# A change to a kernel

A Trainium2 kernel in Tile. Each change is traced through the code before it is run; then its result is given, and at the end why.

## The inputs

From the reference program:

~~~python
D_MODEL = 2048
BATCH = 1
SEQ = 512
DEPTH = 1
GRID_W = 64
CTX_LEN = 256
D_MIX = D_MODEL
D_S5 = D_MIX // 2
D_CONV = D_MIX - D_S5
S5_GROUP = 16
S5_GROUPS = D_S5 // S5_GROUP
S5_STATE = 64
N_DIR = 2
CONV_WIDTH = 3
D_IN = 2 * D_S5 + 4 * D_CONV
DEEPNORM_ALPHA = (2.0 * DEPTH) ** 0.25
DEEPNORM_BETA = (8.0 * DEPTH) ** -0.25
LN_EPS = 1e-6
DT_MIN = 1e-3
DT_MAX = 1e-1
kernel_name = 'hybrid_s5_shortconv_deepnorm_dit'
_drawn_inputs = setup_inputs
def setup_inputs(seed: int = 0) -> dict:
    key = jax.random.key(seed)
    ks = jax.random.split(key, 24)
    f32 = jnp.float32
    def nrm(k, shape, s):
        return s * jax.random.normal(k, shape, f32)
    s5_a = (DEPTH, N_DIR, S5_GROUPS, S5_STATE)
    s5_b = (DEPTH, N_DIR, S5_GROUPS, S5_STATE, S5_GROUP)
    s5_c = (DEPTH, N_DIR, S5_GROUPS, S5_GROUP, S5_STATE)
    n_idx = jnp.arange(S5_STATE, dtype=f32)
    return {
        'x': nrm(ks[0], (BATCH, SEQ, D_MODEL), 1.0),
        'c': nrm(ks[1], (BATCH, D_MODEL), 1.0),
        'ctx': nrm(ks[2], (BATCH, CTX_LEN, D_MODEL), 1.0),
        'c_ctx': nrm(ks[3], (D_MODEL,), 1.0),
        'w_ada': nrm(ks[4], (DEPTH, D_MODEL, 3 * D_MODEL), 0.5 * D_MODEL ** -0.5),
        'b_ada': nrm(ks[5], (DEPTH, 3 * D_MODEL), 0.02),
        'w_in': nrm(ks[6], (DEPTH, D_MODEL, D_IN), D_MODEL ** -0.5),
        's5_a_re': -0.5 + nrm(ks[7], s5_a, 0.01),
        's5_a_im': math.pi * n_idx + nrm(ks[8], s5_a, 0.01),
        's5_log_dt': jax.random.uniform(ks[9], (DEPTH, N_DIR, S5_GROUPS), f32,
                                        math.log(DT_MIN), math.log(DT_MAX)),
        's5_b_re': nrm(ks[10], s5_b, (2 * S5_GROUP) ** -0.5),
        's5_b_im': nrm(ks[11], s5_b, (2 * S5_GROUP) ** -0.5),
        's5_c_re': nrm(ks[12], s5_c, S5_STATE ** -0.5),
        's5_c_im': nrm(ks[13], s5_c, S5_STATE ** -0.5),
        's5_d': nrm(ks[14], (DEPTH, D_S5), 1.0),
        'w_glu': nrm(ks[15], (DEPTH, D_S5, D_S5), D_S5 ** -0.5),
        'b_glu': nrm(ks[16], (DEPTH, D_S5), 0.02),
        'conv_w': nrm(ks[17], (DEPTH, CONV_WIDTH, D_CONV), CONV_WIDTH ** -0.5),
        'conv_b': nrm(ks[18], (DEPTH, D_CONV), 0.02),
        'w_out': nrm(ks[19], (DEPTH, D_MIX, D_MODEL), DEEPNORM_BETA * D_MIX ** -0.5),
        'ln_g': 1.0 + nrm(ks[20], (DEPTH, D_MODEL), 0.02),
        'ln_b': nrm(ks[21], (DEPTH, D_MODEL), 0.02),
    }
def setup_inputs(seed=0):
    import zlib
    import numpy as np
    out = dict(_drawn_inputs(seed))
    spreads = {}
    factors = {'ctx': 64.0,
     'c_ctx': 64.0,
     'b_ada': 6.986,
     's5_a_re': 64.0,
     's5_a_im': 64.0,
     's5_log_dt': 64.0,
     's5_b_re': 64.0,
     's5_b_im': 64.0,
     's5_c_re': 64.0,
     's5_c_im': 64.0,
     'w_glu': 6.407,
     'b_glu': 64.0,
     'conv_b': 32.255,
     'ln_g': 8.265,
     'ln_b': 7.949}
    for name, (base, spread) in spreads.items():
        noise = np.random.default_rng([zlib.crc32(name.encode()), seed]).standard_normal(out[name].shape)
        drawn = base * np.exp(spread * noise) if base else spread * noise
        out[name] = __import__('jax').numpy.asarray(drawn.astype(out[name].dtype))
    for name, factor in factors.items():
        out[name] = (out[name] * factor).astype(out[name].dtype)
    return out
~~~

## The kernel

This version passes the check below. Parts that the changes do not touch are left out, as marked.

~~~python
import math
from contextlib import ExitStack
import concourse.bass as bass
import concourse.tile as tile
from concourse import mybir
from concourse._compat import with_exitstack
F32 = mybir.dt.float32
F32R = mybir.dt.float32r
I32 = mybir.dt.int32
AF = mybir.ActivationFunctionType
OP = mybir.AluOpType
P = 128
D = 2048
KT = 16
SEQ = 512
CTX = 256
L = 8
NCH = 64
NCX = 32
NU = NCH + NCX
NG = 64
H = 16
ALPHA = 2.0 ** 0.25
EPS = 1e-6
MAGIC = 12582912.0
class _Clock:
    def __init__(self):
        self.t = {"pe": 0.0, "dve": 0.0, "act": 0.0, "pool": 0.0, "sp": 0.0}
        self.hw = self.floor = self.bw = 0.0
        self.last = None
        self.wr, self.rd, self.who = {}, {}, {}
    @staticmethod
    def key(x):
        return getattr(x, "tensor", x).name
    def ready(self, *xs):
        return max(self.wr.get(self.key(x), 0.0) for x in xs)
    def free(self, x):
        k = self.key(x)
        return max(self.wr.get(k, 0.0), self.rd.get(k, 0.0))
class _Pool:
    def __init__(self, cm, clock):
        self._cm, self._c, self._rings, self._all = cm, clock, {}, []
    def __enter__(self):
        self._p = self._cm.__enter__()
        self._floor = self._c.floor
        return self
    def __exit__(self, *a):
        if a[0] is None:
            self._c.floor = max([self._c.floor] + [self._c.free(t) for t in self._all])
        return self._cm.__exit__(*a)
    def tile(self, shape, dt, name, tag=None, bufs=1):
        t = self._p.tile(shape, dt, name=name, tag=tag or name, bufs=bufs)
        ring = self._rings.setdefault(tag or name, [])
        ring.append(t)
        self._all.append(t)
        self._c.rd[self._c.key(t)] = self._c.free(ring.pop(0)) if len(ring) > bufs else self._floor
        return t
class _Timed:
    def __init__(self, engine, name, clock):
        self._e, self._n, self._c = engine, name, clock
# ... lines 61 to 77 left out
    def __getattr__(self, what):
        f = getattr(self._e, what)
        def call(*a, **k):
# ... lines 81 to 97 left out
            else:
                if e == "dve" and any(c.key(x) == c.last for x in ins):
                    start += 0.12
                end = start + self.cost(what, a)
# ... lines 102 to 119 left out
):
# ... lines 121 to 123 left out
    ve, ac = _Timed(nc.vector, "dve", clk), _Timed(nc.scalar, "act", clk)
    pe, gp, sp = _Timed(nc.tensor, "pe", clk), _Timed(nc.gpsimd, "pool", clk), _Timed(nc.sync, "sp", clk)
    def pool(**k):
        return _Pool(tc.tile_pool(**k), clk)
    base = ctx.enter_context(pool(name="base", bufs=1))
    dram = ctx.enter_context(tc.tile_pool(name="dram", bufs=1, space=bass.MemoryType.DRAM))
# ... lines 130 to 132 left out
    def spill(nm, shape):
        return [dram.tile(shape, F32, name=f"{nm}{i}") for i in range(8)]
# ... lines 135 to 139 left out
    def slot(name, dt=F32):
        return base.tile([P, SEQ], dt, name=name, tag="hk", bufs=32)
    def cslot(name, dt=F32):
        return hcp.tile([P, CTX], dt, name=name, tag="hc", bufs=32)
    ident = base.tile([P, P], F32, name="ident")
    ones = base.tile([P, P], F32, name="ones")
    cs = base.tile([P, KT, 32], F32, name="cs")
    ss = base.tile([P, KT, 2, 2], F32, name="ss")
    bss = base.tile([P, KT, 2], F32, name="bss")
    cvw = base.tile([P, 8, 3], F32, name="cvw")
    cvb = base.tile([P, 8], F32, name="cvb")
    bgl = base.tile([P, 8], F32, name="bgl")
    def tt(out, a, b, op, e=None):
        (e or ve).tensor_tensor(out, a, b, op=op)
    LA, SA = 7, 2
    raws, his = {}, {}
    items = []
    def pair():
        return [base.tile([P, 512], F32R, name=nm, tag=nm, bufs=3) for nm in ("whi", "wlo")]
    def add(src, consume, alloc=pair):
        items.append((src, consume, alloc))
    st = {"load": 0, "split": 0, "pos": 0}
    def load():
        j = st["load"]
        r = base.tile([P, 512], F32, name="raw", tag="raw", bufs=5)
        sp.dma_start(r, items[j][0])
        raws[j] = r
        st["load"] += 1
    def ahead(i):
        while st["load"] < min(i + LA + 1, len(items)) or st["split"] < min(i + SA + 1, len(items)):
            if st["split"] < min(i + SA + 1, st["load"]):
                j = st["split"]
                hi, lo = items[j][2]()
                r = raws.pop(j)
                ac.activation(hi, r, AF.Copy)
                tt(lo, r, hi.bitcast(F32), OP.subtract)
                his[j] = (hi, lo)
                st["split"] += 1
            else:
                load()
    gens, pend = [], []
    def later(t, fn):
        pend.append((t + 0.5, fn))
    def bg(slack=2.0):
        while True:
# ... lines 185 to 190 left out
            for g in list(gens):
                if ck["dve"] >= ck["pe"] + slack:
                    return
                try:
                    if next(g) != "stall":
                        moved = True
                        break
# ... lines 198 to 203 left out
    def until(cond):
        while not cond():
            yield "stall"
    def drain():
        while gens or pend:
            ck["pe"] += 0.5
            bg()
    def need(cond):
        while not cond():
            ck["pe"] += 0.5
            bg()
    def run_items(upto, idle=False):
        while st["pos"] < upto and (gens or pend or not idle):
            i = st["pos"]
            ahead(i)
            items[i][1](*his.pop(i))
            st["pos"] += 1
            bg()
    PW = prm.tile([P, 2, L, NG], F32, name="PW")
    MW = prm.tile([P, 2, 2, NG], F32, name="MW")
    MC = prm.tile([P, 2, 2, NG], F32, name="MC")
    MT = [prm.tile([P, 2, 2, NG], F32, name=f"MT{i}") for i in range(5)]
    dsk = prm.tile([P, 8, 2], F32, name="dsk")
    lam = prm.tile([P, 3, NG], F32, name="lam")
    eye16 = prm.tile([P, H], F32, name="eye16")
    def make_m(m, z):
        ve.tensor_copy(m[:, 0, 0], z[:, 0])
        ve.tensor_copy(m[:, 0, 1], z[:, 0])
        ve.tensor_copy(m[:, 1, 0], z[:, 1])
        ve.tensor_scalar(m[:, 1, 1], z[:, 1], -1.0, None, op0=OP.mult)
    def bc(ap, n):
        return ap.unsqueeze(1).to_broadcast([ap.shape[0], n] + list(ap.shape[1:]))
    def cmul(o, m, z, tmp):
        tt(tmp, m, bc(z, 2), OP.mult)
        tt(o, tmp[:, 0], tmp[:, 1, ::-1], OP.add)
    def s5_params(hp):
        ve.tensor_copy(eye16, ident[:, 0:H])
        for j in range(1, 4):
            tt(eye16, eye16, ident[:, 32 * j:32 * j + H], OP.add)
        are, aim, ldt = lam[:, 0], lam[:, 1], lam[:, 2]
        n = 0
        def tmp():
            nonlocal n
            n += 1
            return hp.tile([P, NG], F32, name=f"pt{n}", tag="pt", bufs=22)
        def ts(o, a, s1, s2, o1, o2=None):
            if o2 is None:
                ve.tensor_scalar(o, a, s1, None, op0=o1)
            else:
                ve.tensor_scalar(o, a, s1, s2, op0=o1, op1=o2)
        def stt(o, a, s, b, o1, o2):
            ve.scalar_tensor_tensor(o, a, s, b, op0=o1, op1=o2)
        def rnd(o, a, mul, off):
            ts(o, a, mul, off, OP.mult, OP.add)
            ts(o, o, MAGIC, None, OP.add)
            ts(o, o, MAGIC, None, OP.subtract)
        def exp(o, v):
            xc, k, r, y, m = tmp(), tmp(), tmp(), tmp(), tmp()
            ki = hp.tile([P, NG], I32, name=f"ki{n}", tag="ki", bufs=2)
            ts(xc, v, -87.0, 88.0, OP.max, OP.min)
            rnd(k, xc, 1.44269504088896341, 0.0)
            yield 0
            stt(r, k, -0.693359375, xc, OP.mult, OP.add)
            stt(r, k, 2.12194440e-4, r, OP.mult, OP.add)
            ts(y, r, 1.9875691500e-4, None, OP.mult)
            for cf in (1.3981999507e-3, 8.3334519073e-3, 4.1665795894e-2, 1.6666665459e-1, 0.5, 1.0):
                stt(y, y, cf, r, OP.add, OP.mult)
                yield 0
            ts(y, y, 1.0, None, OP.add)
            ts(k, k, 127.0, 8388608.0, OP.add, OP.mult)
            ve.tensor_copy(ki, k)
            tt(y, y, ki.bitcast(F32), OP.mult)
            ts(m, v, -87.0, None, OP.is_ge)
            tt(o, y, m, OP.mult)
        yield from until(lambda: st["pos"] > 18)
        dt, e, th = tmp(), tmp(), tmp()
        yield from exp(dt, ldt)
        yield 0
        tt(th, are, dt, OP.mult)
        yield from exp(e, th)
        yield 0
        tt(th, aim, dt, OP.mult)
        k, r, z, s, c = tmp(), tmp(), tmp(), tmp(), tmp()
        rnd(k, th, 0.636619772367581343, 0.0)
        stt(r, k, -1.5703125, th, OP.mult, OP.add)
        stt(r, k, -4.837512969970703125e-4, r, OP.mult, OP.add)
        stt(r, k, -7.54978995489188e-8, r, OP.mult, OP.add)
        tt(z, r, r, OP.mult)
        ts(s, z, -1.9515295891e-4, 8.3321608736e-3, OP.mult, OP.add)
        tt(s, s, z, OP.mult)
        stt(s, s, -1.6666654611e-1, z, OP.add, OP.mult)
        tt(s, s, r, OP.mult)
        tt(s, s, r, OP.add)
        ts(c, z, 2.443315711809948e-5, -1.388731625493765e-3, OP.mult, OP.add)
        tt(c, c, z, OP.mult)
        stt(c, c, 4.166664568298827e-2, z, OP.add, OP.mult)
        stt(c, c, -0.5, z, OP.add, OP.mult)
        ts(c, c, 1.0, None, OP.add)
        yield 0
        k2, k4, m1, m2, m3, sn, cn = (tmp() for _ in range(7))
        rnd(k2, k, 0.5, -0.25)
        stt(m1, k2, -2.0, k, OP.mult, OP.add)
        rnd(k4, k2, 0.5, -0.25)
        stt(m2, k4, -2.0, k2, OP.mult, OP.add)
        tt(m3, m1, m2, OP.mult)
        stt(m3, m3, -2.0, m1, OP.mult, OP.add)
        tt(m3, m3, m2, OP.add)
        ts(m2, m2, -2.0, 1.0, OP.mult, OP.add)
        ts(m3, m3, -2.0, 1.0, OP.mult, OP.add)
        ts(k2, m1, -1.0, 1.0, OP.mult, OP.add)
        tt(sn, s, k2, OP.mult)
        tt(k4, c, m1, OP.mult)
        tt(sn, sn, k4, OP.add)
        tt(cn, c, k2, OP.mult)
        tt(k4, s, m1, OP.mult)
        tt(cn, cn, k4, OP.add)
        tt(sn, sn, m2, OP.mult)
        tt(cn, cn, m3, OP.mult)
        yield 0
        pw = [hp.tile([P, 2, NG], F32, name=f"pw{i}", tag="pw", bufs=3) for i in range(3)]
        t4 = hp.tile([P, 2, 2, NG], F32, name="pt4")
        a1 = hp.tile([P, 2, NG], F32, name="a1")
        cf = hp.tile([P, 2, NG], F32, name="cf")
        tt(a1[:, 0], e, cn, OP.mult)
        tt(a1[:, 1], e, sn, OP.mult)
        M1 = hp.tile([P, 2, 2, NG], F32, name="M1")
        make_m(M1, a1)
        nr, dn, u1, u2 = tmp(), tmp(), tmp(), tmp()
        ts(nr, a1[:, 0], -1.0, None, OP.add)
        tt(dn, are, are, OP.mult)
        tt(u1, aim, aim, OP.mult)
        tt(dn, dn, u1, OP.add)
        ve.reciprocal(dn, dn)
        tt(u1, nr, are, OP.mult)
        tt(u2, a1[:, 1], aim, OP.mult)
        tt(u1, u1, u2, OP.add)
        tt(cf[:, 0], u1, dn, OP.mult)
        tt(u1, a1[:, 1], are, OP.mult)
        tt(u2, nr, aim, OP.mult)
        tt(u1, u1, u2, OP.subtract)
        tt(cf[:, 1], u1, dn, OP.mult)
        make_m(MC, cf)
        yield 0
        cmul(pw[2], M1, cf, t4)
        make_m(MW, pw[2])
        yield 0
        cur = pw[0]
        ve.memset(cur[:, 0], 1.0)
        ve.memset(cur[:, 1], 0.0)
        for i in range(8):
            gp.tensor_copy(PW[0:64, :, 7 - i, :], cur[0:64])
            gp.tensor_copy(PW[64:128, :, i, :], cur[64:128])
            if i == 0:
                cur = a1
            else:
                nx = pw[1 + i % 2]
                cmul(nx, M1, cur, t4)
                cur = nx
            yield 0
        for i in range(5):
            make_m(MT[i], cur)
            if i < 4:
                nx = pw[1 + i % 2]
                cmul(nx, MT[i], cur, t4)
                cur = nx
            yield 0
    def head():
        with pool(name="head", bufs=1) as hp, \
                pool(name="hps", bufs=1, space=bass.MemoryType.PSUM) as ps:
            c2 = hp.tile([P, KT, 2], F32, name="c2")
            sp.dma_start(c2, c2_in)
            jp = hp.tile([P, P], I32, name="jp")
            gp.iota(jp, pattern=[[1, P]], base=0, channel_multiplier=-1)
            ve.tensor_scalar(ident, jp, 0.0, None, op0=OP.is_equal)
            gp.memset(ones, 1.0)
            gp.memset(cs, 0.0)
            ac.activation(cs[:, :, 0:2], c2, AF.Silu)
            xt = {}
            def load_x(q):
                t = hp.tile([P, D], F32, name="xt", tag="wa", bufs=7)
                if q == 0:
                    for f in range(4):
                        sp.dma_start(t[:, f * 512:(f + 1) * 512], x_in[0:P, f * 512:(f + 1) * 512])
                    xt[q] = t
                    return
                sp.dma_start(t, x_in[q * P:(q + 1) * P] if q < 4 else ctx_in[(q - 4) * P:(q - 3) * P])
                xt[q] = t
            def load_ada(k, hf):
                t = hp.tile([P, D], F32, name="wa", tag="wa", bufs=7)
                (ac if k + hf == 0 else gp).dma_start(t, wada_ss[k, hf])
                return t.rearrange("p (k c) -> p k c", k=8)
            epst = hp.tile([P, 1], F32, name="epst")
            ve.memset(epst, EPS)
            ev = 0
            order = [(k, hf) for k in range(KT) for hf in range(2)]
            wa = {}
            nload = 0
            def ada_ahead(n):
                nonlocal nload
                while nload < min(n, len(order)):
                    wa[order[nload]] = load_ada(*order[nload])
                    nload += 1
            for q in range(6):
                load_x(q)
            acc = [ps.tile([P, 512], F32, name=f"acc{i}") for i in range(6)]
            aps = ps.tile([P, 512], F32, name="aps")
            cps = ps.tile([P, 512], F32, name="cps")
            for k in range(KT):
                if k < 14:
                    xl[k], xc[k] = slot("xl"), cslot("xc")
                else:
                    xl[k] = hp.tile([P, SEQ], F32, name=f"xl{k}")
                    xc[k] = hp.tile([P, CTX], F32, name=f"xc{k}")
            sts, rss = {}, {}
            def stats(q):
                stt = hp.tile([P, 4, 6], F32, name="bst", tag="bst", bufs=2)
                mv = hp.tile([P, 2], F32, name="mv", tag="mv", bufs=3)
                for f in range(4):
                    ve.bn_stats(stt[:, f], xt[q][:, f * 512:(f + 1) * 512])
                    yield
                ve.bn_aggr(mv, stt)
                sts[q] = mv
                rss[q] = rstd_a(hp, mv[:, 1:2], epst)
                yield
            def norm(q):
                t = xt[q]
                yield from rstd_b(rss[q], sts[q][:, 1:2])
                ve.tensor_scalar(t, t, sts[q][:, 0:1], rss[q][:, 3:4], op0=OP.subtract, op1=OP.mult)
            def turn(q):
                t = xt[q]
                for k4 in range(4):
                    b = acc[(4 * q + k4) % 6]
                    for k in range(4):
                        kk = k4 * 4 + k
                        pe.transpose(b[:, k * P:(k + 1) * P], t[:, kk * P:(kk + 1) * P], ident)
                    for k in range(4):
                        kk = k4 * 4 + k
                        dst = xl[kk][:, q * P:(q + 1) * P] if q < 4 else xc[kk][:, (q - 4) * P:(q - 3) * P]
                        ac.activation(dst, b[:, k * P:(k + 1) * P], AF.Copy)
            def ada(k, hf):
                w = wa.pop((k, hf))
                for j in range(8):
                    pe.matmul(aps[32 * (j % 4):32 * (j % 4) + 32, 0:256], cs[:, hf * 8 + j], w[:, j],
                              start=hf == 0 and j < 4, stop=hf == 1 and j > 3)
                ada_ahead(2 * k + hf + 8)
            def do_k(k, whi, wlo, ms):
                lh, ll, ch, cl = hhi[k], hlo[k], chi[k], clo[k]
                for m in ms:
                    wh, wl = whi[:, m * P:(m + 1) * P], wlo[:, m * P:(m + 1) * P]
                    la = acc[m]
                    ca = acc[4 + m // 2][:, (m % 2) * 256:(m % 2) * 256 + 256]
                    for n_, (w, a, b) in enumerate(((wh, lh, ch), (wh, ll, cl), (wl, lh, ch))):
                        first, last = k == 0 and n_ == 0, k == KT - 1 and n_ == 2
                        pe.matmul(la, w, a, start=first, stop=last)
                        pe.matmul(ca, w, b, start=first and m % 2 == 0, stop=last and m % 2 == 1,
                                  skip_group_check=True)
            hbox["do_k"] = do_k
            def combine(k):
                part = hp.tile([P, 256], F32, name="part", tag="part", bufs=2)
                ac.activation(part, aps[:, 0:256], AF.Copy)
                yield
                for f in range(2):
                    pe.transpose(cps[:, f * P:(f + 1) * P], part[:, f * P:(f + 1) * P], ident)
                s = ss[:, k]
                p4 = cps[:, 0:256].rearrange("p (f j m) -> p f m j", f=2, j=4)[:, :, 0:2]
                ve.tensor_reduce(s, p4, op=OP.add, axis=mybir.AxisListType.X)
                tt(s, s, bss[:, k].unsqueeze(2).to_broadcast([P, 2, 2]), OP.add)
                ve.tensor_scalar(s[:, 1], s[:, 1], 1.0, None, op0=OP.add)
                yield
            def modulate(k):
                hhi[k], hlo[k] = slot("hhi", F32R), slot("hlo", F32R)
                chi[k], clo[k] = cslot("chi", F32R), cslot("clo", F32R)
                for m, x, hi, lo in ((0, xl, hhi, hlo), (1, xc, chi, clo)):
                    sh, sc = ss[:, k, 0, m:m + 1], ss[:, k, 1, m:m + 1]
                    ac.activation(hi[k], x[k], AF.Identity, scale=sc, bias=sh)
                    ve.tensor_scalar(x[k], x[k], sc, sh, op0=OP.mult, op1=OP.add)
                    tt(lo[k], x[k], hi[k].bitcast(F32), OP.subtract)
            for _ in stats(0):
                pass
            ada_ahead(1)
            for q in range(6):
                todo = [norm(q)] + ([stats(q + 1)] if q < 5 else [])
                if q == 0:
                    for _ in todo.pop(0):
                        pass
                while todo:
                    for g in list(todo):
                        try:
                            next(g)
                        except StopIteration:
                            todo.remove(g)
                if q == 0:
                    ada_ahead(4)
                    sp.dma_start(bss, b_ss)
                    sp.dma_start(cvw, cv_w)
                    sp.dma_start(cvb, cv_b)
                    sp.dma_start(bgl, b_glu)
                    sp.dma_start(lam, lam_in)
                    sp.dma_start(dsk, dsk_in)
                if q == 5:
                    ada(0, 0)
                    ada(0, 1)
                    c = combine(0)
                    next(c)
                turn(q)
                if q == 2:
                    for _ in range(4):
                        load()
            halves = [(k, ms) for k in range(KT) for ms in ((0, 1), (2, 3))]
            pos = 0
            def half():
                nonlocal pos
                k, ms = halves[pos]
                ahead(k)
                do_k(k, *his[k], ms)
                pos += 1
                if ms[0] == 2:
                    his.pop(k)
                    st["pos"] += 1
                bg()
            for k in range(KT):
                if k > 0:
                    ada(k, 0)
                    if k > 1:
                        half()
                    ada(k, 1)
                    c = combine(k)
                    next(c)
                if k > 1:
                    half()
                if k == 0:
                    ahead(0)
                next(c)
                modulate(k)
            while pos < len(halves):
                half()
            drain()
            for m in range(4):
                put_u(m, acc[m], acc[4 + m // 2][:, (m % 2) * 256:(m % 2) * 256 + 256],
                      hp.tile([P, D], F32, name="ut", tag="wa", bufs=7))
    def rstd_a(pool, var, epst):
        sd = pool.tile([P, 4], F32, name="sd", tag="sd", bufs=3)
        ac.activation(sd[:, 0:1], var, AF.Sqrt, bias=epst)
        return sd
    def rstd_b(sd, var):
        ve.reciprocal(sd[:, 1:2], sd[:, 0:1])
        yield
        ve.tensor_scalar(sd[:, 2:3], var, EPS, sd[:, 1:2], op0=OP.add, op1=OP.mult)
        yield
        tt(sd[:, 2:3], sd[:, 2:3], sd[:, 1:2], OP.mult)
        yield
        ve.tensor_scalar(sd[:, 2:3], sd[:, 2:3], -0.5, 1.5, op0=OP.mult, op1=OP.add)
        yield
        tt(sd[:, 3:4], sd[:, 2:3], sd[:, 1:2], OP.mult)
        yield
    def put_u(m, lat, cx, t):
        t = t[:, :L * NU].rearrange("p (s c) -> p s c", s=L)
        ac.activation(t[:, :, 0:NCH], lat.rearrange("p (s c) -> p s c", s=L), AF.Copy)
        ve.tensor_copy(t[:, :, NCH:NU], cx.rearrange("p (s c) -> p s c", s=L))
        ac.dma_start(Ud[m].rearrange("s p c -> p s c"), t)
    hbox, OB = {}, {}
    for k in range(KT):
        add(w_u[k], None)
    for m in range(4, 8):
        box = {}
        for pc in range(4):
            def f(whi, wlo, m=m, pc=pc, box=box):
                if pc == 0:
                    box["l"], box["c"] = bank(), bank()
                mm3(box["l"], whi, wlo, pc * 4, 4, hhi, hlo, KT)
                mm3(box["c"][:, :CTX], whi, wlo, pc * 4, 4, chi, clo, KT)
                if pc == 3:
                    put_u(m, box["l"], box["c"][:, :CTX], cvp.tile([P, L * NU], F32, name="ut", tag="cvs"))
            add(w_m[m - 4, pc], f)
    def conv_items(i, idx):
        box = {}
        def fin(w, ps):
            if w == 0:
                v = cvp.tile([P, 512], F32, name="cvv", tag="cvv", bufs=2)
                ac.activation(v, ps, AF.Copy)
                box["v"] = v
            elif w == 1:
                s = cvp.tile([P, L * NU], F32, name="cvs", tag="cvs")[:, 0:640].rearrange("p (b c) -> p b c", c=NCH)
                box["s"] = s
                tt(s[:, 1:9], ps.rearrange("p (s c) -> p s c", s=L), box["v"].rearrange("p (s c) -> p s c", s=L), OP.mult)
                b0 = s[:, 0].rearrange("p (r c) -> p r c", c=8)
                b9 = s[:, 9].rearrange("p (r c) -> p r c", c=8)
                b1 = s[:, 1].rearrange("p (r c) -> p r c", c=8)
                b8 = s[:, 8].rearrange("p (r c) -> p r c", c=8)
                gp.memset(b0[:, :, 0:1], 0.0)
                gp.memset(b9[:, :, 7:8], 0.0)
                gp.tensor_copy(b0[:, :, 1:8], b8[:, :, 0:7])
                gp.tensor_copy(b9[:, :, 0:7], b1[:, :, 1:8])
                cv = cvp.tile([P, 512], F32, name="cvt", tag="cvt", bufs=2)
                box["cv"] = cv
                c3 = cv.rearrange("p (s c) -> p s c", s=L)
                ac.activation(c3, s[:, 1:9], AF.Identity, scale=cvw[:, i, 1:2], bias=cvb[:, i:i + 1])
                ve.scalar_tensor_tensor(c3, s[:, 0:8], cvw[:, i, 0:1], c3, op0=OP.mult, op1=OP.add)
                ve.scalar_tensor_tensor(c3, s[:, 2:10], cvw[:, i, 2:3], c3, op0=OP.mult, op1=OP.add)
            elif w == 2:
                tt(box["cv"], ps, box["cv"], OP.mult)
            else:
                z = cvp.tile([P, 512], F32, name="cvv", tag="cvv", bufs=2)
                ac.activation(z, ps, AF.Silu)
                cv = box["cv"]
                tt(cv, cv, z, OP.mult)
                later(clk.ready(cv), lambda: sp.dma_start(Od[i], cv))
        for w in range(4):
            for pc in range(4):
                def f(whi, wlo, w=w, pc=pc):
                    if pc == 0:
                        box["p"] = bank()
                    mm3(box["p"], whi, wlo, pc * 4, 4, hhi, hlo, KT)
                    if pc == 3:
                        fin(w, box["p"])
                add(w_m[idx + w, pc], f)
    for i in range(8):
        conv_items(i, 4 + 4 * i)
    box_z, box_g = {}, {}
    def z_items(m):
        for pc in range(4):
            def f(whi, wlo, pc=pc):
                if pc == 0:
                    box_z[m] = bank()
                mm3(box_z[m], whi, wlo, pc * 4, 4, hhi, hlo, KT)
                if pc == 3:
                    z = cvp.tile([P, 512], F32, name="cvv", tag="cvv", bufs=2)
                    ac.activation(z, box_z[m], AF.Silu)
                    later(clk.ready(z), lambda: sp.dma_start(Zd[m], z))
            add(w_m[36 + m, pc], f)
    def glu_items(m):
        for pc in range(2):
            def f(whi, wlo, pc=pc):
                if pc == 0:
                    box_g[m] = bank()
                    if m == 0:
                        need(lambda: 7 in OB["Glo"])
                    for n in ((0, 1) if m == 0 else (m + 1,) if m < 7 else ()):
                        OB["load_z"](n)
                    OB["load_oc"](m)
                mm3(box_g[m], whi, wlo, pc * 4, 4, OB["Ghi"], OB["Glo"], 8)
                if pc == 1:
                    sg = cvp.tile([P, 512], F32, name="cvt", tag="cvt", bufs=2)
                    ac.activation(sg, box_g[m], AF.Sigmoid, bias=bgl[:, m:m + 1])
                    t = cvp.tile([P, 512], F32, name="cvv", tag="cvv", bufs=2)
                    tt(t, OB["Ghi"][m].bitcast(F32), OB["Glo"][m].bitcast(F32), OP.add)
                    tt(t, t, sg, OP.mult)
                    tt(t, t, OB["zs"].pop(m), OP.mult)
                    ac.activation(OB["OSh"][m], t, AF.Copy)
                    tt(OB["OSl"][m], t, OB["OSh"][m].bitcast(F32), OP.subtract)
            add(w_glu[m, pc], f)
    for m in range(8):
        if m == 7:
            n_conv_a = len(items)
        z_items(m)
    for m in range(8):
        glu_items(m)
    n_in = len(items)
    kept, waiting = {}, set()
    def out_piece(k, b, q, box, whi, wlo):
        oh, ol = (OB["OSh"][k], OB["OSl"][k]) if k < 8 else (OB["OCh"][k - 8], OB["OCl"][k - 8])
        if k == 0:
            box[q] = bank(("mm", "bg")[b % 2])
        c = slice(q * P, (q + 1) * P)
        pe.matmul(box[q], oh[:, c], whi, start=k == 0, stop=False, skip_group_check=True)
        pe.matmul(box[q], oh[:, c], wlo, start=False, stop=False, skip_group_check=True)
        pe.matmul(box[q], ol[:, c], whi, start=False, stop=k == KT - 1, skip_group_check=True)
    for b in range(4):
        box = {}
        for k in range(KT):
            def f(whi, wlo, k=k, b=b, qs=range(4 if b < 3 else 2), box=box):
                if b == 3:
                    kept[k] = (whi, wlo)
                for q in qs:
                    out_piece(k, b, q, box, whi, wlo)
                if b == 0 and k < 8:
                    OB["oc_split"](k)
                if b < 3 and k % 2:
                    n = 8 * b + k // 2
                    OB["load_r"](n) if n < 16 else OB["load_ln"](n - 16)
                if k == KT - 1:
                    need(lambda: b in OB["gate_done"])
                    for q in qs:
                        waiting.add((q, b))
                        gens.append(OB['epi'](q, b, box[q]))
                        if b == 3:
                            gens.append(OB['final'](q))
            add(w_out[b, k], f, pair if b < 3 else lambda k=k: OB["keep"](k))
    head()
    cvp = ctx.enter_context(pool(name="cvp", bufs=1))
    mps = ctx.enter_context(pool(name="mps", bufs=1, space=bass.MemoryType.PSUM, reuse_waits="tile"))
    def mm3(o, whi, wlo, k0, nk, hi, lo, kt):
        for j in range(nk):
            k = k0 + j
            wh, wl = whi[:, j * P:(j + 1) * P], wlo[:, j * P:(j + 1) * P]
            for n_, (w, a) in enumerate(((wh, hi), (wh, lo), (wl, hi))):
                pe.matmul(o, w, a[k], start=k == 0 and n_ == 0, stop=k == kt - 1 and n_ == 2, skip_group_check=True)
    def bank(tag="mm", bufs=4):
        return mps.tile([P, 512], F32, name=tag, tag=tag, bufs=bufs)
    pp_cm = pool(name="pp", bufs=1, side="right")
    pp = pp_cm.__enter__()
    gens.append(s5_params(pp))
    run_items(32)
    drain()
    pp_cm.__exit__(None, None, None)
    hc_cm.__exit__(None, None, None)
    v_cm = pool(name="vst", bufs=1, side="right")
    V = v_cm.__enter__().tile([P, 65, 2, NG], F32, name="vst")
    s5_cm = pool(name="s5", bufs=1, side="right")
    s5 = s5_cm.__enter__()
    def flat(name, tag, n, bufs=1, size=None):
        return s5.tile([P, size or n], F32, name=name, tag=tag, bufs=bufs)[:, :n]
    def b_bar(i, raw, mul):
        t4 = flat("bt4", "t2", 512, size=1024).rearrange("p (w r g h) -> p w r g h", w=2, r=2, g=8)
        b4 = s5.tile([P, 2, 8, H], F32, name="bb", tag="bb")
        cmul4(b4, mul, raw, t4, i)
        return b4
    def cmul4(o, m, z, t4, i):
        for w in range(2):
            tt(t4[:, w], m[:, w, :, 8 * i:8 * i + 8].unsqueeze(3).to_broadcast([P, 2, 8, H]), z, OP.mult)
        tt(o, t4[:, 0], t4[:, 1, ::-1], OP.add)
    def load_uu(i):
        u = s5.tile([P, 8, NU], F32, name="uu", tag="uu", bufs=2)
        gp.dma_start(u, Ud[i].rearrange("s (h g) c -> (s h) g c", g=8))
        return u
    def load_par(src, i, nm):
        t = s5.tile([P] + list(src.shape[2:]), F32, name=nm, tag=nm, bufs=2 if nm == "cr" else 1)
        gp.dma_start(t, src[:, i])
        return t
    def outer(pw, i, terms, o, t1, op):
        def pz(r, z):
            a = pw[:, r, :, 8 * i:8 * i + 8].rearrange("p s g -> p g s").unsqueeze(3).to_broadcast([P, 8, L, H])
            return a, z.unsqueeze(2).to_broadcast([P, 8, L, H])
        tt(o, *pz(*terms[0]), OP.mult)
        yield 0
        tt(t1, *pz(*terms[1]), OP.mult)
        yield 0
        tt(o, o, t1, op)
        yield 0
    def tab(nm, tag):
        return flat(nm, tag, 1024).rearrange("p (g s h) -> p g s h", g=8, s=L)
    t_done, w_done, k_done, y_done, g_done = set(), set(), set(), set(), set()
    marks = {"tree": 1e9, "scan": False}
    def phase_w():
# ... lines 748 to 750 left out
        def turn(i, wr, wi):
            pbs = []
            for q in range(4):
                pb = bank("bg", 4)
                for g in range(2):
                    for r, w in enumerate((wr, wi)):
                        pe.transpose(pb[:, (2 * g + r) * P:(2 * g + r + 1) * P],
                                     w[:, 2 * q + g].rearrange("p s h -> p (s h)"), ident)
                pbs.append(pb)
            later(ck["pe"], lambda: t_done.add(i))
            later(clk.ready(*pbs), lambda: turn_out(i, pbs))
        def turn_out(i, pbs):
            wt = [flat("wt", t, 1024).rearrange("p (g c) -> p g c", g=8) for t in ("t8a", "t8b")]
            for q, pb in enumerate(pbs):
                p4 = pb.rearrange("p (g r c) -> p r g c", g=2, r=2)
                for r in range(2):
                    ac.activation(wt[r][:, 2 * q:2 * q + 2], p4[:, r], AF.Copy)
            wts[i] = wt
            later(clk.ready(*wt, uu[i]), lambda: states(i))
# ... lines 770 to 782 left out
        def states_out(i, pbs):
            cv = flat("cv", f"q{i % 2}", 512, size=1024).rearrange("p (c r g) -> p c r g", r=2, g=8)
            for q, p4 in enumerate(pbs):
                g0 = 8 * i + 2 * q
                vo = V[:, 1:65, :, g0:g0 + 2].rearrange("p c r g -> p g r c")
                co = cv[:, :, :, 2 * q:2 * q + 2].rearrange("p c r g -> p g r c")
                ac.activation(vo[0:64], p4[0:64, :, :, 0:NCH], AF.Copy)
                ac.activation(vo[64:128, :, :, ::-1], p4[64:128, :, :, 0:NCH], AF.Copy)
                ac.activation(co[0:64], p4[0:64, :, :, NCH:NU], AF.Copy)
                ac.activation(co[64:128, :, :, ::-1], p4[64:128, :, :, NCH:NU], AF.Copy)
            n = NCX
            cur = cv
# ... lines 795 to 830 left out
    def phase_scan():
        yield from until(lambda: ck["pe"] > marks["tree"])
        for c in range(64):
            ts = []
            for hf in range(2):
                g = slice(32 * hf, 32 * hf + 32)
                t4 = s5.tile([P, 2, 2, 32], F32, name=f"sc{hf}", tag=f"sc{hf}", bufs=2)
# ... lines 838 to 845 left out
    def phase_y():
        yield from until(lambda: ck["pe"] > marks["tree"])
        br, cr = {}, {}
        def prefetch(i):
            br[i] = load_par(bt_in, i, "br")
            cr[i] = load_par(ct_in, i, "cr")
        prefetch(0)
        PV = [flat(f"pv{d}", f"t9{'ab'[d]}", 1024).rearrange("p (r l g) -> p r l g", r=2, l=L) for d in range(2)]
        for d in range(2):
            for h in range(2):
                src = PW[64 * d:64 * d + 64]
                ac.activation(PV[d][64 * h:64 * h + 64], src[:, :, ::-1] , AF.Copy)
        bfw = []
        for i in range(2):
            bfw.append([s5.tile([P, 144], F32, name=f"{nm}{i}", tag=f"{nm}{i}") for nm in ("bf", "bw")])
# ... lines 861 to 863 left out
        def kern(i, vr, vi, bf, bw):
            kp = bank("bg", 4)
            k5 = kp[:, 0:480].rearrange("p (q c) -> p q c", q=2)
            for q in range(2):
                for part, (v, lw) in enumerate(((vr, bf), (vi, bw))):
                    for j in range(4):
                        g = 4 * q + j
                        o = k5[32 * j:32 * j + 32, q, 112 - 112 * part:240 - 112 * part]
                        pe.matmul(o, lw[:, g * H:g * H + 32], v[:, g].rearrange("p s h -> p (s h)"),
                                  start=q + part == 0, stop=q + part == 2, skip_group_check=True)
            later(ck["pe"], lambda: k_done.add(i))
            later(clk.ready(k5), lambda: kern_out(i, k5, vr, vi))
        def kern_out(i, k5, vr, vi):
            ks = flat("ks", "q2", 480, size=512).rearrange("p (q c) -> p q c", q=2)
            ac.activation(ks, k5, AF.Copy)
            for q in range(2):
                ve.scalar_tensor_tensor(ks[:, q, 112:128], eye16, dsk[:, i, q:q + 1], k5[:, q, 112:128],
                                        op0=OP.mult, op1=OP.add)
            ac.dma_start(Kd[i].rearrange("q p c -> p q c"), ks)
            later(clk.ready(Kd[i]), lambda: gens.insert(0, kern_in(i, vr, vi)))
        def kern_in(i, vr, vi):
# ... lines 885 to 895 left out
            for r in range(2):
                for d in range(2):
                    o = hxx[64 * r:64 * r + 64, d]
                    ac.activation(o[:, :, ::-1] if d else o, V[64 * d:64 * d + 64, 0:64, r, gs].rearrange("p c g -> p g c"),
                                  AF.Copy)
            later(clk.ready(tl, uu, hxx), lambda: outp(i, vr, vi, tl, uu, hxx))
        def outp(i, vr, vi, tl, uu, hxx):
            yp = bank("bg", 4)
            for g in range(8):
                o = yp[64 * (g % 2):64 * (g % 2) + 64, 128 * (g // 2):128 * (g // 2) + 128]
                ops = [(hxx[:, r, g], v[:, g].rearrange("p s h -> p (s h)")) for r, v in enumerate((vr, vi))]
                for n, (w, a) in enumerate(ops + [(uu[:, g, 0:NCH], tl[:, g])]):
                    pe.matmul(o, w, a, start=g < 2 and n == 0, stop=g > 5 and n == 2, skip_group_check=True)
            later(clk.ready(yp), lambda: y_out(i, yp))
            later(ck["pe"], lambda: y_done.add(i))
        def y_out(i, yp):
            if i > 0 and i - 1 not in g_done:
                later(ck["pe"] + 0.5, lambda: y_out(i, yp))
                return
            ys = flat("ys", "q3", 512)
            ac.activation(ys, yp, AF.Copy)
            later(clk.ready(ys), lambda: y_turn(i, ys))
        def y_turn(i, ys):
            yt = bank("bg", 4)
            for q in range(4):
                pe.transpose(yt[:, q * P:(q + 1) * P], ys[:, q * P:(q + 1) * P], ident)
            ud = flat("ud", "q3", 512)
            def fin():
                ac.activation(ud, yt, AF.Gelu_apprx_tanh)
                ac.dma_start(Gd[i], ud.rearrange("p (g c) -> p g c", g=8))
                g_done.add(i)
            later(clk.ready(yt), fin)
# ... lines 928 to 956 left out
    OSh = [ep.tile([P, SEQ], F32R, name=f"OSh{i}") for i in range(8)]
    OSl = [ep.tile([P, SEQ], F32R, name=f"OSl{i}") for i in range(8)]
    gate = ep.tile([P, D], F32, name="gate")
    def gslot(name):
        return ep.tile([P, SEQ], F32R, name=name, tag="gs", bufs=16)
    Ghi, Glo = {}, {}
    def g_load():
        ts = {}
        def ld(i):
            t = ep.tile([P, SEQ], F32, name="graw", tag="graw", bufs=2)
            sp.dma_start(t, Gd[i].rearrange("(t h) g c -> (h g) t c", t=L))
            ts[i] = (t, clk.ready(t))
# ... lines 969 to 971 left out
        for i in range(8):
            t, when = ts[i]
            yield from until(lambda: ck["pe"] > when)
            Ghi[i], Glo[i] = gslot("ghi"), gslot("glo")
            ac.activation(Ghi[i], t, AF.Copy)
            tt(Glo[i], t, Ghi[i].bitcast(F32), OP.subtract)
            if i + 2 < 8:
# ... lines 979 to 981 left out
    def gate_bg():
        ws = {}
        def ld(n):
            if n < 64:
                ws[n] = ep.tile([P, 512], F32, name="gw", tag="wk", bufs=12)
                gp.dma_start(ws[n], wada_g[n // 16, :, n % 16])
        yield from until(lambda: 7 in Glo and ck["pe"] >= clk.ready(Glo[7]))
        sp.dma_start(gate, bass.AP(tensor=b_g.tensor, offset=b_g.offset, ap=[[0, P], [1, D]]))
        for n in range(8):
            ld(n)
        for b in range(4):
            acc = ep.tile([P, 512], F32, name="gacc", tag="gacc")
            for k in range(KT):
# ... lines 995 to 1001 left out
                yield 0
            yield from until(lambda: ck["pe"] >= clk.ready(acc) + 2.0 and not waiting)
            p = (st["pos"] - n_in) // KT
            pb = bank("bg" if p < 0 else ("bg", "mm")[p % 2])
# ... lines 1006 to 1011 left out
    def keep(k):
        def one(h):
            n = 2 * k + h
            if n < 12:
                return ep.tile([P, 512], F32R, name="wk", tag="wk", bufs=12)
            if n < 20:
                return slot("wk", F32R)
            if n < 26:
                tag, p = (("graw", ep), ("zs", ep), ("cvv", cvp))[(n - 20) // 2]
                return p.tile([P, 512], F32R, name="wk", tag=tag, bufs=2)
            return base.tile([P, 512], F32R, name="wk", tag=("whi", "wlo")[h], bufs=3)
        return one(0), one(1)
    def load_z(m):
        zs[m] = ep.tile([P, SEQ], F32, name="zs", tag="zs", bufs=2)
        sp.dma_start(zs[m], Zd[m])
    def load_oc(m):
        OC[m] = slot("oc")
        sp.dma_start(OC[m], Od[m])
# ... lines 1030 to 1032 left out
    def oc_split(i):
        OCh[i], OCl[i] = gslot("och"), gslot("ocl")
        ac.activation(OCh[i], OC[i], AF.Copy)
        tt(OCl[i], OC[i], OCh[i].bitcast(F32), OP.subtract)
    run_items(n_in)
    R, lg, lb = {}, [], []
    def load_r(n):
        b, q = divmod(n, 4)
        R[q, b] = slot("res")
        sp.dma_start(R[q, b], x_in[q * P:(q + 1) * P, b * 512:(b + 1) * 512])
    def load_ln(n):
        lst, src = ((lg, ln_g), (lb, ln_b))[n % 2]
        b = n // 2
        t = slot("lnp")
        sp.dma_start(t, bass.AP(tensor=src.tensor, offset=src.offset + b * 512, ap=[[0, P], [1, 512]]))
        lst.append(t)
    bst = cvp.tile([P, 4, 4, 6], F32, name="obst")
    epst = cvp.tile([P, 1], F32, name="oeps")
    ve.memset(epst, EPS)
    def epi(q, b, ps):
        sl = slice(b * 512, (b + 1) * 512)
        t = cvp.tile([P, 512], F32, name="ept", tag="cvt", bufs=2)
        tt(t, ps, gate[:, sl], OP.mult)
        waiting.discard((q, b))
        yield 0
        ve.scalar_tensor_tensor(R[q, b], R[q, b], ALPHA, t, op0=OP.mult, op1=OP.add)
        ve.bn_stats(bst[:, q, b], R[q, b])
        yield 0
    def final(q):
        mv = cvp.tile([P, 2], F32, name="omv", tag="omv", bufs=2)
# ... lines 1063 to 1065 left out
        for _ in rstd_b(sd, mv[:, 1:2]):
            pass
        rs = sd[:, 3:4]
        nb = cvp.tile([P, 1], F32, name="onb", tag="onb", bufs=2)
# ... lines 1070 to 1096 left out
    def wtile(w, n):
        k, m = w.shape
        return asc(w.reshape(k // (P * n), n, P, m // P, P).transpose(3, 0, 2, 1, 4)).reshape(m // P, k // (P * n), P, n * P)
# ... lines 1100 to 1104 left out
    def hg(a, axis):
        a = np.moveaxis(a, axis, -1)
        a = a.reshape(a.shape[:-1] + (8, 8, H)).swapaxes(-1, -2).reshape(a.shape)
        return np.moveaxis(a, -1, axis)
# ... lines 1109 to 1120 left out
    def bpar(re, im, perm):
        t = np.stack([re[0], im[0]]).transpose(perm)
        return asc(t.reshape(P, 2, 8, 8, H).transpose(0, 2, 1, 3, 4))
# ... lines 1124 to 1150 left out
def kernel(**inputs):
# ... lines 1152 to 1158 left out
    for name, a in _layout(inputs).items():
        arrays[f"in_{name}_dram"] = a
        args.append(nc.dram_tensor(f"in_{name}_dram", a.shape, _mybir.dt.from_np(a.dtype), kind="ExternalInput").ap())
    args.append(nc.dram_tensor("out_0_dram", (SEQ, D), _mybir.dt.float32, kind="ExternalOutput").ap())
# ... lines 1163 to 1168 left out
~~~

## The check

Each version is built for the chip and then run in the instruction-level simulator with its race detector on. The run must end, and the outputs must be finite and agree with the reference within bounds. A version can fail by a data race, a semaphore race, a deadlock, NaN or inf, wrong values, a read of memory that it has not written, or a refusal by the build. The simulator fills memory that was never written with NaN and refuses most reads of bytes that still belong to an earlier tile. Tile gives a tile its slot at its first write; tiles of one tag take their slots in the order in which the code first writes them, while other ready work may be reordered; a deadlock over slots is found when the kernel is built.

## Change 1, to the kernel above

~~~diff
--- before.py
+++ after.py
@@ -405,6 +405,8 @@
                     nload += 1
             for q in range(6):
                 load_x(q)
+            for _ in range(3):
+                load()
             acc = [ps.tile([P, 512], F32, name=f"acc{i}") for i in range(6)]
             aps = ps.tile([P, 512], F32, name="aps")
             cps = ps.tile([P, 512], F32, name="cps")
@@ -439,7 +441,10 @@
                     for k in range(4):
                         kk = k4 * 4 + k
                         dst = xl[kk][:, q * P:(q + 1) * P] if q < 4 else xc[kk][:, (q - 4) * P:(q - 3) * P]
-                        ac.activation(dst, b[:, k * P:(k + 1) * P], AF.Copy)
+                        if q == 5 and k % 2:
+                            ve.tensor_copy(dst, b[:, k * P:(k + 1) * P])
+                        else:
+                            ac.activation(dst, b[:, k * P:(k + 1) * P], AF.Copy)
             def ada(k, hf):
                 w = wa.pop((k, hf))
                 for j in range(8):
@@ -500,15 +505,16 @@
                     sp.dma_start(bgl, b_glu)
                     sp.dma_start(lam, lam_in)
                     sp.dma_start(dsk, dsk_in)
-                if q == 5:
+                if q == 4:
                     ada(0, 0)
                     ada(0, 1)
                     c = combine(0)
                     next(c)
+                if q == 5:
+                    next(c)
                 turn(q)
-                if q == 2:
-                    for _ in range(4):
-                        load()
+                if q == 4:
+                    ahead(0)
             halves = [(k, ms) for k in range(KT) for ms in ((0, 1), (2, 3))]
             pos = 0
             def half():
@@ -531,9 +537,7 @@
                     next(c)
                 if k > 1:
                     half()
-                if k == 0:
-                    ahead(0)
-                next(c)
+                    next(c)
                 modulate(k)
             while pos < len(halves):
                 half()
~~~

### Trace

1. The diff, hunk by hunk.
- Hunk 1: three `load()` calls follow the six `load_x(q)`. Tag "raw" (bufs=5), `st["load"]` becomes 3.
- Hunk 2: in `turn`, for q == 5 and odd k, the copy from PSUM tile `b` (an `acc`) to `xc[kk]` moves from ScalarE to `ve.tensor_copy`.
- Hunk 3: `ada(0,0)`, `ada(0,1)`, `combine(0)` and its first `next(c)` move from q == 5 to q == 4. A second `next(c)` runs at q == 5. The four `load()` at q == 2 go. `ahead(0)` moves to after `turn(4)`. Touches "wa" (bufs=7), `aps`, `cps`, "part", `ss[:, 0]`, "raw", "whi"/"wlo" (bufs=3).
- Hunk 4: `if k == 0: ahead(0)` goes, and `next(c)` moves under `if k > 1:`.

2. Hunk 1. `items` is filled by the `add` loops before `head()`, so `items[0..2][0]` exist. Three tiles take three of five "raw" slots and wait for no slot. Source and shape are those of the removed loads.

3. Hunk 2. `dst = xc[kk][:, 128:256]` for q = 5, fp32 in SBUF. The source is fp32 PSUM, one PSUM input, which VectorE may read. Banks for q = 5: `(20 + k4) % 6` = 2, 3, 4, 5. In each bank ScalarE reads columns 0:128 and 256:384, VectorE reads 128:256 and 384:512. Do they collide? The Trainium skill, "PSUM — Partial Sum Buffer", states that two engines on one bank and quadrant collide even when both only read disjoint columns. All four reads are of the one tile `b`, outside any critical section, and Tile serializes a same-bank pair of two engines within a tensor. That ordering closes it. The bytes read were written by the four `pe.transpose` calls just above. On VectorE the neighbours are combine(0)'s `tensor_scalar` on `ss` and modulate(0)'s `tensor_scalar` on `xl[0]`; neither shares bytes with the odd-k `xc` tiles.

4. Hunk 3, tag "wa". Is a slot cycle formed by running ada one step earlier? Order of first writes: xt0..xt5 (six slots), wa(0,0) from `ada_ahead(1)` (seventh), then `ada_ahead(4)` at q == 0 adds wa(0,1), wa(1,0), wa(1,1), which need xt0, xt1, xt2 released by `turn(0..2)`. At q == 4, `ada(0,0)` reads wa(0,0), which has a slot; `ada(0,1)` reads wa(0,1), freed by `turn(0)`, long before. `ada_ahead(8)` adds indices 4..7 and `ada_ahead(9)` index 8. Their slots come from xt3 (turn(3), earlier), wa(0,0), wa(0,1), xt4 and xt5. `turn(4)` and `turn(5)` depend on `norm`, on `acc` and on the ScalarE/VectorE copies, none of which needs a GpSimd DMA of indices 4..8. The waiting `gp.dma_start` calls therefore hold up nothing that frees their slots.

5. Hunk 3, `ahead(0)` after `turn(4)`. With LA = 7, SA = 2 it runs until load = 8 and split = 3. Start: load 3, split 0. Splits 0, 1, 2 run first (`split < min(3, load)`), taking all three "whi" and "wlo" slots and releasing raw0..raw2. Loads 3..7 then take two free slots and the three released ones: five live of five. No wait reaches past `turn(5)`. Hi/lo 0..2 stay held until `do_k`, and the next split (3) comes from `ahead(1)` inside `half()`, after both halves of k = 0.

6. combine(0). First `next(c)` at q == 4: `ac.activation(part, aps[:, 0:256], AF.Copy)` reads what the 16 matmuls of ada(0,0), ada(0,1) wrote on all four quadrants. Second `next(c)` at q == 5 runs the transposes into `cps`, `ve.tensor_reduce(s, p4, ...)`, the add of `bss[:, 0]` (DMA at q == 0) and the `+1.0`, then stops at the second `yield`. `ss[:, 0]` is written before `modulate(0)`. `c` is the same variable of `head` across the trips.

7. Hunk 4. The loop now reads:
`if k > 0: ada(k,0); if k > 1: half(); ada(k,1); c = combine(k); next(c)`
`if k > 1: half(); next(c)`
`modulate(k)`
- k = 0: neither block; `modulate(0)` reads `ss[:, 0]`, written in step 6.
- k = 1: first block runs: `part` is filled from `aps`, the generator stops at the first `yield`. `k > 1` is false, so no second `next(c)`. `modulate(1)` follows.
- k = 2: `c = combine(2)` rebinds `c`; combine(1) is dropped at its first `yield`. Both `next(c)` run and `ss[:, 2]` is written.
- k = 8 and k = 15: as k = 2.

8. Who writes `ss[:, 1]`? `ss = base.tile([P, KT, 2, 2], F32, name="ss")` has no memset and no DMA: the memsets in `head` cover `ones`, `cs` and `epst`, and the DMAs at q == 0 fill `bss`, `cvw`, `cvb`, `bgl`, `lam`, `dsk`. The only printed writer is `s = ss[:, k]` in the second part of `combine(k)`, and combine(1) was never put in `gens`, so `bg()` and `drain()` do not resume it. `modulate(1)` takes `sh, sc = ss[:, 1, 0, m:m + 1], ss[:, 1, 1, m:m + 1]` and issues `ac.activation(hi[k], x[k], AF.Identity, scale=sc, bias=sh)` and `ve.tensor_scalar(x[k], x[k], sc, sh, ...)`. These read bytes 16..31 of each partition of `ss`, on all 128 partitions, which no instruction has written. The tile has its slot from the write of `ss[:, 0]`, so the build has an address for the operand.

9. What follows from that read. Unwritten memory holds NaN, so `hhi[1]`, `hlo[1]`, `chi[1]`, `clo[1]` become NaN. `do_k(1, ...)` adds them into `acc[0..5]`, and every accumulation by `mm3` over `hhi`/`hlo` with KT = 16 includes k = 1. NaN reaches the output, after the read in step 8.

10. Does the dropped generator hang anything? "part" has bufs=2: part0 is released by its transposes at q == 5; part1 is written and never read, so its release depends on the write alone; part2 finds a slot. Dropped with the block are two transposes into `cps` and three VectorE operations with their waits; `aps` is still ordered by the `part` copy before `ada(2,0)`. `halves`: k = 2..15 give 28 `half()` calls and `while pos < len(halves)` the last 4 of 32, unchanged.

11. Left out: the bodies of `_Timed.__getattr__`, `cost` and part of `bg`; nothing above rests on them.

12. Weighing. The mixed ScalarE/VectorE reads of `acc[2..5]` are serialized within the tile, and the "wa", "raw" and "whi"/"wlo" counts close. One fault is certain on every schedule: `modulate(1)` reads `ss[:, 1]`, which lost its only writer when `next(c)` moved under `if k > 1:`. The read of unwritten bytes comes first and the NaN is its consequence. The forecast is a failure by a read of memory never written, with NaN as the form it takes if the scalar-operand read itself is let through.

Verdict before the run: it reads memory that it has not written, or goes out of bounds (chance of passing: 2 in 100).

### Result

The version read memory that it had not written, or went out of bounds.

~~~text
RuntimeError: Attempt to read data for sbuf tensor ss_111 (id: 9) accessed memory that's uninitialized
~~~

## Trying a fix

Step 8 found this fault: the message's `ss_111` (id: 9) is the tile `ss`, and the uninitialized bytes are `ss[:, 1]` read by `modulate(1)`. A repair must resume `combine(1)` once, without resuming the twice-advanced `combine(0)`.

~~~diff
--- before.py
+++ after.py
@@ -538,4 +538,5 @@
                 if k > 1:
                     half()
+                if k > 0:
                     next(c)
                 modulate(k)
~~~

Every `combine(k)` now gets exactly two `next(c)` calls: k = 0 at q == 4 and q == 5, the others inside this loop. Each `ss[:, k]` is therefore written before `modulate(k)`, and no generator is advanced a third time. The patch adds no tile or slot. The remaining risk is a second fault in the moved `ahead(0)`, the early loads or the mixed PSUM reads, whose counts closed in the trace, so a pass is likely. Chance of passing: 93 in 100.

The patched version passed the check.

The pass confirms that resuming `combine(1)` before `modulate(1)` cures the fault, and that the moved `ahead(0)`, the early loads and the mixed `xc` copies pass together with it; no run tested those hunks alone, and the patched version was not run on a chip. The patch adds no order beyond the lost write and gives up no part of the change. No other printed place shows the same slip.

## Why change 1 failed

The rule comes from the code: every k needs both `next(c)` calls on its own generator before `modulate(k)`. In the original kernel an unconditional `next(c)` protected these reads. A chip would be harmed too (not run): scale and shift for k = 1 would be whatever SBUF held, and `hhi[1]`, `hlo[1]`, `chi[1]`, `clo[1]` feed the matmuls.

The trace in hindsight. The forecast was right. Steps 7 and 8 decided it: the loop run by hand at k = 1, and the search for writers of `ss`. The result settles the doubt of step 12: the simulator stops on the unwritten read, so the NaN path of step 9 was not run. The kernel built, and the patched version passed with the `ahead(0)` of step 5 in place, which agrees with the slot counts of steps 4, 5 and 10. The mixed ScalarE/VectorE reads of step 3 stand in the patched version too; that pass settles nothing about the chip. Step 8's claim about `gens`, `bg()` and `drain()` touches a partly left-out body, without bearing on the finding.

To carry over. When a `next()` on a staged generator is peeled out of a loop or moved under a condition, count the calls per trip for the first few indices and confirm that each trip still reaches the stage that writes what the following call reads.
